# A change to a kernel

A Trainium2 kernel in raw Bass. Each change is traced through the code before it is run; then its result is given, and at the end why.

## The inputs

From the reference program:

~~~python
D_MODEL = 1024
BATCH = 1
SEQ = 256
DEPTH = 2
MEM_LEN = 256
HEAD_DIM = 64
LRU_WIDTH = 256
LRU_BLOCKS = 4
LRU_BLOCK = LRU_WIDTH // LRU_BLOCKS
CONV_WIDTH = 4
LRU_C = 8.0
FOX_HEADS = 8
FOX_WIDTH = FOX_HEADS * HEAD_DIM
RET_HEADS = 4
RET_WIDTH = RET_HEADS * HEAD_DIM
MIX_WIDTH = LRU_WIDTH + FOX_WIDTH + RET_WIDTH
SPLIT_SIZES = (LRU_WIDTH, LRU_WIDTH, FOX_WIDTH, FOX_WIDTH, FOX_WIDTH, FOX_HEADS, RET_WIDTH, RET_WIDTH, RET_WIDTH, RET_WIDTH)
IN_WIDTH = sum(SPLIT_SIZES)
CROSS_HEADS = 4
CROSS_HEAD_DIM = D_MODEL // CROSS_HEADS
D_FF = ((8 * D_MODEL + 3 * 256 - 1) // (3 * 256)) * 256
Q_BLOCK = 128
RET_CHUNK = 128
ROPE_THETA = 10000.0
EPS = 1e-6
DEPTH_2 = 1
D_MIX = D_MODEL
N_HEADS = 8
N_KV_HEADS = 2
D_ATTN = N_HEADS * HEAD_DIM
D_KV = N_KV_HEADS * HEAD_DIM
WINDOW = 128
BLOCK = 128
D_GMLP = D_MIX - D_ATTN
CHUNK = 128
N_GMLP_GROUPS = 8
GMLP_GROUP_DIM = D_GMLP // N_GMLP_GROUPS
D_IN = D_ATTN + 2 * D_KV + 2 * D_GMLP
N_EXPERTS = 16
CAPACITY_FACTOR = 2
def setup_inputs(seed=0):
    out = dict(first_inputs(seed))
    for name, value in second_inputs(seed + 1).items():
        if name != "x":
            out[name + "_2"] = value
    return out
def setup_inputs(seed=0):
    import zlib
    import numpy as np
    out = dict(_drawn_inputs(seed))
    spreads = {}
    factors = {'b_rg': 8.0,
     'b_ig': 8.0,
     'post_ffn_g': 3.208,
     'b_ada_2': 6.329,
     'norm_pre_mix_2': 3.564,
     'norm_post_mix_2': 4.075,
     'sink_2': 64.0,
     'sgu_ln_g_2': 21.609,
     'sgu_ln_b_2': 200.0,
     'b_s_2': 5.673,
     'norm_out_attn_2': 5.071,
     'norm_out_gmlp_2': 5.338,
     'norm_post_ffn_2': 4.462}
    for name, (base, spread) in spreads.items():
        noise = np.random.default_rng([zlib.crc32(name.encode()), seed]).standard_normal(out[name].shape)
        drawn = base * np.exp(spread * noise) if base else spread * noise
        out[name] = __import__('jax').numpy.asarray(drawn.astype(out[name].dtype))
    for name, factor in factors.items():
        out[name] = (out[name] * factor).astype(out[name].dtype)
    return out
~~~

## The kernel

This version passes the check below. Parts that the changes do not touch are left out, as marked.

~~~python
from contextlib import ExitStack
import math
import numpy as np
import concourse.bass as bass
from concourse import mybir
F32 = mybir.dt.float32
I32 = mybir.dt.int32
F32R = mybir.dt.float32r
ALU = mybir.AluOpType
ACT = mybir.ActivationFunctionType
AX = mybir.AxisListType
EPS = 1e-6
# ... lines 13 to 19 left out
    for _n, _k in (("pre_mix", 8), ("pre_cross", 8), ("pre_ffn", 8), ("conv_w", 8), ("conv_b", 2),
                   ("b_rg", 2), ("b_ig", 2), ("lam", 2)):
        _col(f"{_n}{_l}", _k)
# ... lines 23 to 28 stand in the diff
    c = np.zeros((128, NCONST), np.float32)
    p = np.arange(128)
    c[:, 0:128] = np.eye(128)
    c[:, C_MASK + 128:C_MASK + 256] = np.where(p[None, :] <= p[:, None], 0.0, NEG)
    gamma = np.log1p(-np.exp2(-5.0 - np.arange(4)))
    diff = p[None, :] - p[:, None]
    for h in range(4):
        own = np.where(diff >= 0, np.exp(gamma[h] * np.maximum(diff, 0)), 0.0) / 8
        c[:, C_DEC + 384 * h:C_DEC + 128 + 384 * h] = own
        c[:, C_DEC + 128 + 384 * h:C_DEC + 256 + 384 * h] = np.exp(gamma[h] * (diff + 128)) / 8
        c[:, C_DEC + 256 + 384 * h:C_DEC + 384 + 384 * h] = own
    for t in range(2):
        d = np.abs(128 * t + p[:, None] - np.arange(256)[None, :])
# ... lines 42 to 48 stand in the diff
class Signals:
    def __init__(self, nc, ctx):
        self.nc, self.ctx, self.sems, self.count, self.value, self.first = nc, ctx, {}, {}, {}, True
# ... lines 52 to 55 left out
    def up(self, family, *key, by=1):
        n = self.count[family] = self.count.get(family, 0) + by
        assert ((family, *key) not in self.value) if self.first else self.value[(family, *key)] == (family, n), (family, key)
        self.value[(family, *key)] = (family, n)
        return self.sem(family), by
    def step(self, family):
        self.count[family] = self.count.get(family, 0) + 1
        return self.sem(family), 1
# ... lines 64 to 67 left out
    def at(self, *name):
        family, n = self.value.get(name, (name[0], 1)) if self.first else self.value[name]
        return self.sem(family), n
# ... lines 71 to 75 left out
class Banks:
# ... lines 77 to 81 left out
    def take(self, name, hold):
        i = self.next % 4
        while i in self.held.values():
            i = (i + 1) % 4
        self.next = i + 1
        self.n[i] += 1
        self.uses[name] = (i, self.n[i])
        if hold:
            self.held[name] = i
        return i, self.n[i]
# ... lines 92 to 110 left out
class Beside:
# ... lines 112 to 115 left out
    def step(self, n=1):
        for _ in range(n):
            for jobs in self.lanes:
                if jobs:
                    try:
                        next(jobs[0])
                    except StopIteration:
                        jobs.pop(0)
# ... lines 124 to 133 stand in the diff
    return ap.rearrange("p a b -> p (a b)")
def two(ap):
    return ap.rearrange("p (a b) -> p a b", a=2)
def part(pair, *ix):
    return [x[ix] for x in pair]
def memory(nc, ctx):
    M = Memory()
    def sb(name, shape, dt=F32, at=ctx):
        return at.enter_context(nc.sbuf_tensor(name, shape, dt))
    M.PS = ctx.enter_context(nc.psum_tensor("PS", [128, 8, 512], F32))
# ... lines 144 to 150 stand in the diff
    J1 = C1[:, NCONST + 512:NCONST + 512 + 3584]
    M.ID = M.CST[:, 0:128]
    M.XN, M.GA = (N1[:, 2048 * i:2048 * i + 2048].rearrange("p (a b) -> p a b", a=2) for i in range(2))
    M.PP = [J1[:, 512 * i:512 + 512 * i] for i in range(3)]
    M.PQ = [J1[:, 1536 + 512 * i:2048 + 512 * i] for i in range(2)]
    M.JK = J1[:, 2560:3584]
    M.DG, M.D2, M.D3 = (M.JK[:, 256 * i:256 * i + 256] for i in range(1, 4))
    M.TEMP = [M.JK[:, 256 * i:256 * i + 256] for i in range(4)]
    M.SQ = M.JK[:, 256:768]
    M.PT = sb("PT", [128, PC["n"]])
    M.X = sb("X", [128, 2, 1024])
    M.WR = sb("WR", [128, 8, 16])
    M.T = sb("T", [128, 288])
    M.CSN = sb("CSN", [128, 4, 32])
    M.WF = sb("WF", [128, 8, 8])
    M.ONE = sb("ONE", [128, 8], F32R)
    M.FH, M.FL = (sb(n, [128, 64], F32R)[:, 0:64].rearrange("p (a b) -> p a b", a=8) for n in ("FH", "FL"))
    with ExitStack() as first:
        M.S = sb("S", [128, 10240], F32, first)
        M.BD = sb("BD", [128, 4, 128], F32, first)
        M.MEM = [sb(n, [128, 8, 256], F32R, first) for n in ("MEMh", "MEMl")]
        M.HT = [sb(n, [128, 8, 256], F32R, first) for n in ("HTh", "HTl")]
        M.W = sb("W", [128, 2048 * NW], F32, first)
        M.SLOT = [M.W[:, 2048 * i:2048 * i + 2048] for i in range(NW)]
        M.SLOT = M.SLOT[-1:] + M.SLOT[:-1]
        M.WH = [sb(f"WH{i}", [128, 2048], F32R, first) for i in (1, 0)][::-1]
# ... lines 177 to 183 stand in the diff
    M.WRG, M.FOLD, M.LC, M.LP = BD[:, 0:144], BD[:, 144:160], M.WF[:, :, :].rearrange("p a b -> p (a b)")[:, 0:16], M.DG
# ... lines 185 to 194 stand in the diff
        if len(shape) == 2:
# ... lines 196 to 202 stand in the diff
    M.LX = view(5120, 2, 259)
    M.RQ, M.RK, M.RV, M.RG = (view(6144 + 512 * i, 2, 256) for i in range(4))
    M.QR, M.KR, M.S1 = view(8192, 2, 256), view(8704, 2, 256), view(9216, 2, 256)
    M.R1, M.R2 = (v.rearrange("p (t h f) -> p t h f", t=2, h=4) for v in (M.DG, M.D2))
    M.ZF = [v[0:8, :] for v in (M.DG, M.D2, M.D3, M.JK[:, 0:256])]
    M.CN = M.MX[0][0:72, 6, :]
    M.ANG = M.S[:, 9728:9792].rearrange("p (t f) -> p t f", t=2)
# ... lines 210 to 215 stand in the diff
    M.AS = [M.AK[:, :, 32 * i:32 * i + 32] for i in range(4)]
    M.AW = [view(3072 + 2048 * i, 8, 256) for i in range(2)]
    M.K2, M.V2 = view(1024, 2, 256), view(1536, 2, 128)
    M.VG, M.UG = view(1792, 2, 512), view(2816, 2, 512)
    M.G1, M.G2 = view(3840, 2, 512), view(4864, 2, 512)
    M.WS, M.LN = view(5888, 8, 128), view(6912, 2, 512)
    M.AT, M.GM = view(7936, 2, 512), view(8960, 2, 512)
    M.HD = [view(4096 + 704 * i, 704) for i in range(2)]
    M.HH = [view(5504 + 704 * i, 22, 32) for i in range(2)]
    M.SG = [view(6912 + 256 * i, 256) for i in range(2)]
    M.R4 = view(7424, 2, 128)
    M.DN = [view(8192 + 1024 * i, 2, 512) for i in range(2)]
    M.small, at = {}, 0
    for name, n in (("mhalf", 1), ("warm", 1), ("zero", 1), ("ss4", 4), ("ms", 2), ("rs", 2), ("rs2", 2), ("spl", 4),
                    ("sp1", 4), ("sp2", 4), ("sp3", 4), ("sp4", 4), ("sp5", 4), ("hb", 8), ("cs", 8), ("MT", 32),
                    ("gs", 16), ("bf", 2), ("snk", 8), ("nmx", 16), ("mxx", 16), ("sms", 16), ("rcp", 16), ("esk", 16),
# ... lines 232 to 237 stand in the diff
    up, at, same, M = C.sig.up, C.sig.at, C.sig.same, C.M
    PS, HT, MX, MEM, X, S = M.PS, M.HT, M.MX, M.MEM, M.X, M.S
# ... lines 240 to 242 left out
    def take(name, hold=False):
        i, k = C.banks.take(name, hold)
        if k > 1:
            e.wait_ge(C.sig.sem(f"bank{i}"), k - 1)
        return PS[:, 4 + i, :]
    def free(*use):
        return C.free(use)
    def drop(name):
        C.banks.held.pop(name)
    def mm(o, l, r, start, stop):
        return e.matmul(o, l, r, start=start, stop=stop, skip_group_check=True)
# ... lines 254 to 263 left out
    def proj_t(name, l, n, src, to, off=0, norm=None):
        m, u = unit(name, l, "cols", n, off)
        ps = two(take(to, hold=True))
        for j in range(2):
            for k in range(8):
                if norm and j == 0:
                    e.wait_ge(*at("biased_low", k) if norm == ("mix2",) else at("lo", norm, k))
# ... lines 271 to 277 left out
    def proj_r(name, l, n, src, to, off=0):
        m, u = unit(name, l, "cols", n, off)
        ps = two(take(to, hold=True))
# ... lines 281 to 289 left out
    def y_unit(name, l, n, src, y, of=None, start=False, last=False):
# ... lines 291 to 324 left out
    def busy(name, n):
        use = ("busy", *name)
        ps = take(use)
        for _ in range(n):
            ins = mm(ps[:, 0:256], M.ID, M.CST[:, 0:256], True, True)
        ins.then_inc(*C.freed(*use))
# ... lines 331 to 371 left out
        ps, acc, ones = take(("ada", n)), products(i, M), M.CST[:, C_ONES:C_ONES + 128]
        if sec in (2, 5):
            ins = mm(ps[:, 0:256], ones, acc, True, True)
        elif sec in (3, 4):
# ... lines 376 to 634 left out
    def second():
# ... lines 636 to 665 left out
        def turned(h):
            P = M.PP[h % 3]
            e.wait_ge(*(at("pt_out", "second", h - 1) if h else at("yfree", "ffn", 1, 1, 0)))
            e.wait_ge(*at("exp", "second", h))
# ... lines 670 to 673 left out
            ins.then_inc(*up("pt", "second", h))
        def values(c):
            e.wait_ge(*(at("o2_out", 2 * c - 1) if c else at("yfree", "ffn", 1, 1, 1)))
            e.wait_ge(*at("pt_out", "second", 2 * c + 1))
# ... lines 678 to 684 left out
            ins.then_inc(*up("pv", "second", 2 * c + 1))
# ... lines 686 to 715 left out
        ps = take(("lc",))
        e.wait_ge(*at("wr"))
        e.wait_ge(*at("gs"))
# ... lines 719 to 742 left out
    def turn_x(t):
        e.wait_ge(*at("x", "mix2", t, 1))
# ... lines 745 to 750 left out
        ps = take(("lgp", t))
# ... lines 752 to 763 left out
    ps = take(("lg",))
    for t in range(2):
        e.wait_ge(*free("lgp", t))
        ins = mm(ps[:, 16 * t:16 * t + 16], M.LP[:, 128 * t:128 * t + 128], M.FOLD, True, True)
    ins.then_inc(*up("full", "lg"))
    aff = M.small["aff"]
    busy(("exp", 2), 3)
    ps = take(("aff_t",))
    e.wait_ge(*at("aff"))
# ... lines 773 to 794 stand in the diff
        i = place(C.loads)
        e.wait_ge(*at(f"b{i}", C.loads))
        C.loads += 1
        return M.BIG[i]
    def pair():
# ... lines 800 to 808 stand in the diff
        ins.then_inc(*up("chunk", C.loads - 1))
    def spare(name):
# ... lines 811 to 815 left out
    def turn_gates(ex):
        ps = spare(("sg", ex))
# ... lines 818 to 820 left out
        ins.then_inc(*up("full", "sg", ex))
    def scatter(ex, hf):
        e.wait_ge(*at(f"dn{hf}", ex))
        e.wait_ge(*free("sg", ex))
        for t in range(2):
            ps = spare(("scat", ex, hf, t))
            mm(ps, M.SG[ex % 2][:, 128 * t:128 * t + 128], M.DN[ex % 2][:, hf, :], True, True).then_inc(
                *up("full", "scat", ex, hf, t))
    def carry(ex, t):
        e.wait_ge(*at("hidden", ex, 1))
        for hf in range(2):
            e.wait_ge(*free("scat", ex - 1, hf, t))
            mm(PS[:, 2 * t + hf, :], M.ID, M.YA[:, t, 512 * hf:512 * hf + 512], True, False)
    def scatter_last(ex):
        e.wait_ge(*free("sg", ex))
        for t in range(2):
            for hf in range(2):
                if t == 0:
                    e.wait_ge(*at(f"dn{hf}", ex))
                mm(PS[:, 2 * t + hf, :], M.SG[ex % 2][:, 128 * t:128 * t + 128], M.DN[ex % 2][:, hf, :], False, True).then_inc(
# ... lines 841 to 855 left out
    def down(ex, i):
# ... lines 857 to 860 left out
        for hf in range(2):
# ... lines 862 to 873 left out
            elif i == 3:
                ins.then_inc(*up("down4", ex, 0))
        if i == 3:
            same(("down4", ex, 1), ("chunk", C.loads - 1))
# ... lines 878 to 895 stand in the diff
                        e.wait_ge(*at("hidden" if m else "gate", ex - 1, 1))
# ... lines 897 to 918 stand in the diff
                down(ex, i)
            for hf in range(2):
# ... lines 921 to 930 left out
def scalar_program(e, C):
    up, at, M, K = C.sig.up, C.sig.at, C.M, C.M.small
    PS, HT, MX, MEM, X = M.PS, M.HT, M.MX, M.MEM, M.X
    beside = Beside()
    step, now, free, freed = C.sig.step, C.sig.now, C.free, C.freed
# ... lines 936 to 941 left out
    def high(m):
# ... lines 943 to 945 left out
        e.activation(M.WH[m % 2][:, :], M.SLOT[m % NW], ACT.Copy).then_inc(*up("high", m))
# ... lines 947 to 962 left out
    def full(*use):
        e.wait_ge(*at("full", *use))
        i, _ = C.banks.uses[use]
        return PS[:, 4 + i, :]
# ... lines 967 to 972 left out
    def scaled(name, src=X, dst=M.XN1):
        for t in range(2):
            e.wait_ge(*at("rstd", name, t))
            e.activation(dst[:, t, 512:1024], src[:, t, 512:1024], ACT.Copy, scale=K["rs"][:, t:t + 1]).then_inc(
                *up("scaled_second", name, t))
    def turning(name, dst, first, chunks, gain):
        for k0 in range(0, chunks, 2):
            ps = two(full("turn", name, k0))
            for k in (k0, k0 + 1):
                g = 1.0 if gain is None else gain[:, k:k + 1]
                e.activation(dst[0][:, first + k, :], ps[:, k - k0, :], ACT.Identity, scale=g).then_inc(*up("hi", name, k))
# ... lines 984 to 991 left out
    def normed(name, gain):
        for k in range(8):
            e.wait_ge(*at("turned_in", *name, k % 4))
            if k >= 4:
                e.wait_ge(*at("lo", name, k - 4))
            e.activation(HT[0][:, k, :], two(PS[:, k % 4, :])[:, k // 4, :], ACT.Identity, scale=gain[:, k:k + 1]).then_inc(
# ... lines 998 to 1007 left out
    def post_squares(y, src=None):
        for t in range(2):
            for h in range(2):
# ... lines 1011 to 1014 left out
                e.activation(M.SQ, i, ACT.Square, scale=1.0 / 32, accum_out=K["ss4"][:, 2 * t + h:2 * t + h + 1]).then_inc(
                    *up("ysq", *y, t, h))
    def fill_out(l, kind, n):
        if kind == "k":
            e.activation(M.CK[:, 2 * n:2 * n + 2, :], two(full("k", l, n)), ACT.Copy).then_inc(*freed("k", l, n))
        else:
            e.activation(M.CV[:, :, 256 * n:256 * n + 256], two(full("v", l, n)), ACT.Copy).then_inc(*freed("v", l, n))
# ... lines 1022 to 1172 left out
        ps = two(full("rg", l))
        e.wait_ge(*at("rot", l, 0, 1))
        e.activation(M.S1, ps, ACT.Tanh, scale=0.5).then_inc(*up("rg_tanh", l))
# ... lines 1176 to 1257 left out
    e.activation(K["warm"], K["zero"], ACT.Square).then_inc(*step("act_step"))
# ... lines 1259 to 1276 left out
    def second():
# ... lines 1278 to 1280 left out
        for k0 in (0, 4):
            for k in (k0 + 2, k0 + 3):
                e.wait_ge(*at("turned_in", "mix2", k % 4))
                if k >= 4:
                    e.wait_ge(*at("biased_low", k - 4))
                e.activation(M.TEMP[k % 4], two(PS[:, k % 4, :])[:, k // 4, :], ACT.Identity, scale=K["gs"][:, k:k + 1],
                             bias=K["MT"][:, k:k + 1]).then_inc(*C.sig.step("act_step"))
            for k in range(k0, k0 + 4):
                e.wait_ge(*(now("act_step") if k % 4 > 1 else at("biased", k)))
                e.activation(HT[0][:, k, :], M.TEMP[k % 4], ACT.Copy).then_inc(*up("hi", ("mix2",), k))
        def q_out(n):
            e.activation(M.QT[:, 2 * n:2 * n + 2, :], two(full("q2", n)), ACT.Copy, scale=0.125).then_inc(*freed("q2", n))
        def scores(h):
            P = M.PP[h % 3]
            e.wait_ge(*at("nmx", "second", h))
# ... lines 1296 to 1298 left out
            e.activation(K["esk"][:, 2 * h:2 * h + 2], K["nmx"][:, 2 * h:2 * h + 2], ACT.Exp, bias=K["snk"][:, h:h + 1]).then_inc(
                *up("exp", "second", h))
        def turned(h):
            e.wait_ge(*at("pt", "second", h))
            if h >= 2:
                e.wait_ge(*at("pv", "second", h - 2))
            e.activation(M.PQ[h % 2], PS[:, 2, :], ACT.Copy).then_inc(*up("pt_out", "second", h))
            if h == 7:
                C.sig.same(("yfree", "heads2", 1, 0), ("pt_out", "second", h))
        def step(i, between=None, *args):
            if 2 <= i < 10:
                turned(i - 2)
            if between:
                between(*args)
            if i < 8:
                scores(i)
# ... lines 1315 to 1317 left out
        def gelu_square(name, n):
            y, t1, _ = gelu_views(name, n)
            e.activation(y, two(full(name + "g", n)), ACT.Copy).then_inc(*freed(name + "g", n))
# ... lines 1321 to 1324 left out
        def gelu_tanh(name, n):
            _, t1, t2 = gelu_views(name, n)
            e.wait_ge(*at("gelu_poly", name, n))
            e.activation(t2, t1, ACT.Tanh, scale=float(np.sqrt(2 / np.pi))).then_inc(*up("gelu_tanh", name, n))
# ... lines 1329 to 1331 left out
        ps = full("kv2")
        e.wait_ge(*at("k2"))
        e.activation(M.V2, two(ps[:, 256:512]), ACT.Copy).then_inc(*freed("kv2"))
# ... lines 1335 to 1347 left out
        def half_scaled(name, src, rs):
            e.wait_ge(*at("rstd", name, 0))
            e.activation(src[:, 0, :], src[:, 0, :], ACT.Copy, scale=rs[:, 0:1]).then_inc(*up("scaled_second", name, 0))
        e.wait_ge(*at("gated2", 0))
# ... lines 1352 to 1359 left out
        unit()
        unit()
# ... lines 1362 to 1401 stand in the diff
def vector_program(e, C):
    up, at, M, K = C.sig.up, C.sig.at, C.M, C.M.small
    PS, HT, MX, MEM, X = M.PS, M.HT, M.MX, M.MEM, M.X
    beside = Beside()
    now, free, freed, same = C.sig.now, C.free, C.freed, C.sig.same
# ... lines 1407 to 1412 left out
    def step():
        return C.sig.step("dve_step")
    def own():
        e.wait_ge(*now("dve_step"))
    def ts(o, i, s1, s2, o1, o2=None):
        return e.tensor_scalar(o, i, s1, None, o1) if o2 is None else e.tensor_scalar(o, i, s1, s2, o1, o2)
    def stt(o, a, s, b, o1, o2):
        return e.scalar_tensor_tensor(out=o, in0=a, scalar=s, in1=b, op0=o1, op1=o2)
    def low(m):
        i = m % 2
        e.wait_ge(*at("high", m))
        e.tensor_tensor(M.WL[i][:, :], M.SLOT[m % NW], M.WH[i][:, :].bitcast(F32),
                        ALU.subtract).then_inc(*up("low", m))
        done.add(m)
    def low_half(m, p):
        i, c = m % 2, slice(1024 * p, 1024 * p + 1024)
        e.wait_ge(*at("high", m))
        e.tensor_tensor(M.WL[i][:, c], M.SLOT[m % NW][:, c], M.WH[i][:, c].bitcast(F32),
                        ALU.subtract).then_inc(*(up("low", m) if p else up("low", m, "half")))
# ... lines 1432 to 1452 left out
    def full(*use):
        e.wait_ge(*at("full", *use))
        i, _ = C.banks.uses[use]
        return PS[:, 4 + i, :]
    def mean_square(name, ready, t, out):
        e.wait_ge(*ready)
        stt(K["ms"][:, t:t + 1], K["ss4"][:, 2 * t:2 * t + 1], EPS, K["ss4"][:, 2 * t + 1:2 * t + 2], ALU.add, ALU.add).then_inc(
            *up(out, *name, t))
    def norm_head(name, src=X, dst=M.XN1, together=False, between=None):
# ... lines 1462 to 1466 left out
        for t in range(2):
            if not together:
                mean_square((name,), at("sq", name, t, 1), t, "ms")
            e.wait_ge(*at("rstd", name, t))
            ts(dst[:, t, 0:512], src[:, t, 0:512], K["rs"][:, t:t + 1], None, ALU.mult).then_inc(*up("scaled_first", name, t))
    def normed(name, gain):
        for k in range(8):
            e.wait_ge(*at("hi", name, k))
            stt(HT[1][:, k, :], two(PS[:, k % 4, :])[:, k // 4, :], gain[:, k:k + 1], HT[0][:, k, :].bitcast(F32), ALU.mult, ALU.subtract).then_inc(
# ... lines 1476 to 1497 left out
    def post_norm(y, gain, src=None, tmp=M.TMP, between=None, before_sum=None):
        for t in range(2):
            if t and between:
                between()
            for h in range(2):
                if h:
                    mean_square(y, at("ysq", *y, t, 1), t, "pms")
                else:
                    e.wait_ge(*at("ysq", *y, t, 0))
                c = slice(512 * h, 512 * h + 512)
                i = PS[:, 2 * t + h, :] if src is None else src[:, t, c]
                g = gain[:, c]
                e.tensor_tensor(tmp[:, t, c], i, g, ALU.mult).then_inc(*up("yfree", *y, t, h))
            if t and before_sum:
                before_sum()
            e.wait_ge(*at("prs", *y, t))
            for h in range(2):
                c = slice(512 * h, 512 * h + 512)
                e.wait_ge(*at("yfree", *y, t, h))
                stt(X[:, t, c], tmp[:, t, c], K["rs2"][:, t:t + 1], X[:, t, c], ALU.mult, ALU.add).then_inc(*up("x", *y, t, h))
# ... lines 1518 to 1539 left out
        ps, sec, j = PS[:, 4 + i, :], n // 4, n % 4
# ... lines 1541 to 1550 left out
        stt(o, i, 1.0 if sec in (1, 4) else 0.0, b, ALU.add, ALU.add).then_inc(*freed("ada", n))
# ... lines 1552 to 1599 left out
        e.tensor_copy(K["amx"], K["posf"].bitcast(I32)).then_inc(*step())
# ... lines 1601 to 1667 left out
            e.tensor_tensor_scan(ZF[0], ZF[2], K["zero"][0:8, :].broadcast_to([8, 256]), 0.0, ALU.add, ALU.add).then_inc(*step())
# ... lines 1669 to 1723 left out
        ps = two(full("lx", l))
# ... lines 1725 to 1812 left out
        ps = two(full("rg", l))
# ... lines 1814 to 1911 left out
        ins = e.tensor_copy(M.ONE[64 * i:64 * i + 64, :], M.ID[0:64, 0:8])
# ... lines 1913 to 1929 left out
    def second():
        nonlocal here
        e.wait_ge(*free("ada", 23))
        e.tensor_tensor(K["gs"][:, 0:8], par("npm2", 0, 8), K["MT"][:, 8:16], ALU.mult)
        e.tensor_tensor(K["gs"][:, 8:16], par("npf2", 0, 8), K["MT"][:, 24:32], ALU.mult).then_inc(*up("gs"))
# ... lines 1935 to 1990 left out
        def gelu_out(name, n):
            y, _, t2 = gelu_views(name, n)
            e.wait_ge(*at("gelu_tanh", name, n))
            stt(y, t2, 1.0, y, ALU.add, ALU.mult).then_inc(*up("gelu", name, n))
# ... lines 1995 to 2004 left out
        def layer_norm():
            e.wait_ge(*at("ln_rs"))
            ts(K["rs"], K["rs"], 0.5, None, ALU.mult).then_inc(*step())
            own()
            for t in range(2):
                v = M.VG[:, t, :]
                ts(v, v, K["mv"][:, 2 * t:2 * t + 1], K["rs"][:, t:t + 1], ALU.subtract, ALU.mult).then_inc(*up("ln_c", t))
        unit()
        unit()
        e.wait_ge(*at("gb", "mix2"))
        e.tensor_tensor(M.GA[:, 0, :], M.GA[:, 0, :], M.GB, ALU.mult).then_inc(*up("ga_mix"))
        ps = full("kv2")
# ... lines 2017 to 2044 left out
        def spatial(t):
            ps = full("sgu", t)
            e.tensor_tensor(M.GM[:, t, :].rearrange("p (g c) -> p g c", g=8), ps.rearrange("p (g c) -> p g c", g=8),
                            par("b_s", 0, 8).unsqueeze(2).broadcast_to([128, 8, 64]), ALU.add).then_inc(*freed("sgu", t))
        def gated(t):
# ... lines 2050 to 2052 left out
            stt(o, o, 0.5, M.UG[:, t, :], ALU.mult, ALU.mult).then_inc(*up("gated2", t))
# ... lines 2054 to 2057 left out
        def half_scaled(name, src, rs):
            e.wait_ge(*at("rstd", name, 1))
            ts(src[:, 1, :], src[:, 1, :], rs[:, 1:2], None, ALU.mult).then_inc(*up("scaled_first", name, 1))
# ... lines 2061 to 2065 left out
        e.wait_ge(*at("gated2", 1))
# ... lines 2067 to 2074 left out
        ts(K["amx"][:, 0:1], K["ss4"][:, 1:2], 1.0 / 512, EPS, ALU.mult, ALU.add).then_inc(*up("ms", ("at",), 0))
        half_scaled(("at",), M.AT, K["rs"])
        e.tensor_copy(M.LC, full("lc")[:, 0:16]).then_inc(*freed("lc"))
        run_all(turning(("gm",), MX, 4, 4, par("nog2", 0, 4)))
        unit()
        run_all(turning(("at",), MX, 0, 4, par("noa2", 0, 4)))
# ... lines 2081 to 2086 stand in the diff
        unit()
        unit()
# ... lines 2089 to 2100 stand in the diff
            *freed("x_t", 1, a))
        if a == 0:
            mean_square((("exp",),), at("sq", ("exp",), 1, 1), 1, "ms")
    e.tensor_copy(M.LP[:, 128:256], full("lgp", 1)[:, 0:128]).then_inc(*freed("lgp", 1))
    lg, aff = full("lg"), K["aff"]
    for t in range(2):
        e.wait_ge(*at("rstd", ("exp",), t))
        c = slice(16 * t, 16 * t + 16)
        ins = stt(aff[:, c], lg[:, c], K["rs"][:, t:t + 1], M.LC, ALU.mult, ALU.add)
    ins.then_inc(*freed("lg"))
    e.wait_ge(*free("lg"))
# ... lines 2112 to 2118 stand in the diff
    for t in range(2):
# ... lines 2120 to 2127 stand in the diff
        e.max(m8, src).then_inc(*step())
        own()
        e.match_replace(wk, m8, src, -1.0).then_inc(*(step() if i else freed("aff_t")))
        if i:
            own()
        else:
# ... lines 2134 to 2157 stand in the diff
            o, g, u = M.HD[e2][:, 352 * hf:352 * hf + 352], PS[:, hf, 0:352], PS[:, 2 + hf, 0:352]
            e.wait_ge(*at("h_tanh", ex, hf))
            stt(o, o, 1.0, g, ALU.add, ALU.mult).then_inc(*up("gate", ex, hf))
            e.wait_ge(*at("gate", ex, hf))
            e.wait_ge(*at("gu", ex, 1))
            stt(o, o, 0.5, u, ALU.mult, ALU.mult).then_inc(*up("hidden", ex, hf))
        if ex >= 2:
# ... lines 2165 to 2170 stand in the diff
                e.tensor_copy(M.DN[e2][:, 1, :], PS[:, 5, :]).then_inc(*up("dn1", ex))
            for t in range(2 if ex < 15 else 0):
                o = M.YA[:, t, 512 * hf:512 * hf + 512]
                e.wait_ge(*at("full", "scat", ex, hf, t))
                i, _ = C.banks.uses[("scat", ex, hf, t)]
# ... lines 2176 to 2178 left out
                else:
                    e.wait_ge(*free("scat", ex - 1, hf, t))
# ... lines 2181 to 2183 left out
def gpsimd_program(e, C):
    up, at, M, K, D = C.sig.up, C.sig.at, C.M, C.M.small, C.D
    free = C.free
    def power(o, i, n):
        return e.tensor_tensor(o, i, K["mhalf"] if n == 1 else K["mhalf"].broadcast_to([128, n]), ALU.pow)
    def rstd(name, rs=K["rs"], ms=K["ms"]):
        for t in range(2):
            e.wait_ge(*at("ms", name, t))
            power(rs[:, t:t + 1], ms[:, t:t + 1], 1).then_inc(*up("rstd", name, t))
# ... lines 2193 to 2196 left out
    def gain(row, *to):
        e.dma_start(M.GB, row.broadcast_to([128, 1024])).then_inc(*up("gb", *to, by=16))
    e.memset(K["mhalf"], -0.5)
    e.memset(K["zero"], 0.0)
    e.memset(flat(M.BD[:, :, :]), 0.0).then_inc(*up("set"))
    e.wait_ge(*at("set"))
    for l in range(2):
        rstd(("mix", l))
        e.wait_ge(*at("lo", ("mix", l), 7))
        e.dma_start(M.WF[:, :, :], D["w_in"][l][:, 2048:2056].rearrange("(k p) n -> p k n", p=128)).then_inc(*up("wf", l, by=16))
        for g, wg in enumerate(("w_rg", "w_ig")):
            for c in range(2):
                for h in range(2):
                    key = (l,) if (g, c, h) == (1, 1, 1) else (l, g, c, h)
                    e.dma_start(M.BD[64 * h:64 * h + 64, 2 * g + c, 64 * h:64 * h + 64], D[wg][l, 2 * c + h]).then_inc(
                        *up("bd", *key, by=16))
        if l == 0:
            e.dma_start(M.WR[:, :, :], D["w_router_2"][0].rearrange("(p k) n -> p k n", k=8)).then_inc(*up("wr", by=16))
# ... lines 2215 to 2219 left out
        for n, (raw, res) in enumerate(((M.S1, M.RQ), (M.QR, M.RK))):
            x, o = (v.rearrange("p t (h s f) -> p t h s f", h=4, s=2) for v in (raw, res))
            e.wait_ge(*free("rk" if n else "rq", l))
            for s in range(2):
# ... lines 2224 to 2228 left out
                e.tensor_tensor(o[:, :, :, s], M.R1, M.R2, ALU.add if s else ALU.subtract).then_inc(*up("rot", l, n, s))
# ... lines 2230 to 2241 left out
        if l:
            e.wait_ge(*at("y", "cross", 1))
            for g in range(2):
                e.dma_start(M.GA[:, g, :], D["b_ada_2"][0:1, 2048 + 3072 * g:3072 + 3072 * g].broadcast_to([128, 1024])).then_inc(
# ... lines 2246 to 2251 left out
    e.dma_start(M.WS, D["w_st"]).then_inc(*up("ws", by=16))
    e.dma_start(M.LN[:, 0, :], D["sgu_ln_g_2"][0:1, :].broadcast_to([128, 512])).then_inc(*up("ln", 0, by=16))
    e.dma_start(M.LN[:, 1, :], D["sgu_ln_b_2"][0:1, :].broadcast_to([128, 512])).then_inc(*up("ln", by=16))
    e.wait_ge(*at("ln_ms"))
    power(K["rs"], K["ms"], 2).then_inc(*up("ln_rs"))
# ... lines 2257 to 2263 left out
    rstd(("gm",), K["rs2"])
    rstd(("at",), K["rs"], K["amx"])
    e.wait_ge(*at("full", "turn", ("gm",), 2))
# ... lines 2267 to 2283 stand in the diff
    up, at, same, M, K, D = C.sig.up, C.sig.at, C.sig.same, C.M, C.M.small, C.D
    units = C.units.all
    def load_unit(m):
# ... lines 2287 to 2293 left out
        e.dma_start(M.SLOT[m % NW].rearrange("p (a b) -> p a b", a=a),
                    src.rearrange("(k p) n -> p k n", p=128)).then_inc(*up(f"w{m % NW}", m, by=16))
# ... lines 2296 to 2300 left out
    for t in range(2):
        e.dma_start(M.X[:, t, :], D["x"][0, 128 * t:128 * t + 128, :]).then_inc(*up(f"x{t}", by=16))
        for h in range(2):
            same(("x", t, h), (f"x{t}",))
    e.dma_start(M.CST[:, 0:128], D["consts"][:, 0:128]).then_inc(*up("id", by=16))
    load_unit(0)
    e.dma_start(M.PT[:, :], D["params"]).then_inc(*up("par", by=16))
    e.dma_start(K["posf"].bitcast(I32), D["positions_t"]).then_inc(*up("sm", 0, by=16))
    e.dma_start(K["bf"][0:8, :], D["fox_b_t"]).then_inc(*up("sm", 1, by=16))
    e.dma_start(K["snk"], D["sink_2"].broadcast_to([128, 8])).then_inc(*up("sm", by=16))
# ... lines 2311 to 2313 left out
    e.dma_start(M.CST[:, 128:NCONST], D["consts"][:, 128:NCONST]).then_inc(*up("cst", by=16))
    for t in range(2):
        e.dma_start(M.XN[:, t, :], D["mem"][0, 128 * t:128 * t + 128, :]).then_inc(*up(f"mem{t}", by=16))
# ... lines 2317 to 2324 left out
    c, user = 0, {}
    def buffer():
        nonlocal c
# ... lines 2328 to 2333 stand in the diff
            lo, hi = M.PLACE[i]
            e.wait_ge(*at("full", "v", 1, 3))
            e.wait_ge(*at("full", "ug", 1))
            for m in range(n - NW, n):
                if 18944 + 2048 * ((m - 1) % NW) < hi and 18944 + 2048 * ((m - 1) % NW + 1) > lo:
                    e.wait_ge(*at("low", m))
            if hi > 29184:
                e.wait_ge(*at("y", "mix2"))
            elif hi > 27136:
                e.wait_ge(*at("unit", n - 2))
        user[i] = c
        c += 1
        return M.BIG[i], f"b{i}", c - 1
    for ex in range(16):
        for wname in ("w_gate_2", "w_up_2", "w_down_2"):
            w = D[wname][0, ex].rearrange("(p r) d -> p (r d)", p=128)
            for i in range(4):
                if c == EXTRA:
                    e.wait_ge(*at("full", "lg"))
                    e.wait_ge(*at("sq", ("exp",), 1, 1))
                    e.wait_ge(*at("ga_moe"))
# ... lines 2355 to 2369 stand in the diff
                if (ex, wname, i) == (15, "w_down_2", 3):
                    for j, piece in enumerate(PIECES):
                        lo, hi = 512 * piece[0], 512 * piece[-1] + 512
                        e.dma_start(buf[:, lo:hi], w[:, BIG * i + lo:BIG * i + hi]).then_inc(*up(f"piece{j}", 0, by=16))
                    continue
                e.dma_start(buf, w[:, BIG * i:BIG * i + BIG]).then_inc(*up(sem, key, by=16))
    for t in range(2):
        for h in range(2):
            e.wait_ge(*at("x", "moe", t, h))
            e.dma_start(out[0, 128 * t:128 * t + 128, 512 * h:512 * h + 512], M.X[:, t, 512 * h:512 * h + 512]).then_inc(
# ... lines 2380 to 2383 left out
        self.M, self.D, self.sig = M, D, sig
        self.banks, self.units = Banks(), Units()
    def free(self, *use):
        use = use[0] if len(use) == 1 and isinstance(use[0], tuple) else use
        i, k = self.banks.uses[use]
        return self.sig.sem(f"bank{i}"), k
    def freed(self, *use):
        i, _ = self.banks.uses[use]
        return self.sig.sem(f"bank{i}"), 1
def program(nc, D, out):
    with ExitStack() as ctx:
        C = Shared(memory(nc, ctx), D, Signals(nc, ctx))
# ... lines 2396 to 2401 left out
        C.sig.first, C.sig.count = False, {}
# ... lines 2403 to 2435 left out
        parts.append((eighths if s in (3, 4) else rows)(np.asarray(inputs["b_ada_2"])[0, 1024 * s:1024 * s + 1024]))
# ... lines 2437 to 2456 left out
~~~

## The check

Each version is built for the chip and then run in the instruction-level simulator with its race detector on. The run must end, and the outputs must be finite and agree with the reference within bounds. A version can fail by a data race, a semaphore race, a deadlock, NaN or inf, wrong values, a read of memory that it has not written, or a refusal by the build. The simulator fills memory that was never written with NaN and refuses most reads of bytes that still belong to an earlier tile.

## Change 1, to the kernel above

~~~diff
--- before.py
+++ after.py
@@ -23,6 +23,7 @@
 for _n, _k in (("mem", 8), ("npm2", 8), ("noa2", 4), ("nog2", 4), ("npf2", 8), ("b_ada", 48), ("b_s", 8),
                ("c", 8)):
     _col(_n, _k)
+PICKED = 1024.0
 C_ONES, C_FREQ, C_IOTA, C_MASK, C_DEC, C_DIST = 128, 256, 288, 320, 576, 2112
 NCONST = 2624
 def constants():
@@ -42,7 +43,7 @@
         c[:, C_DIST + 256 * t:C_DIST + 256 + 256 * t] = np.where(d <= 128, -d, -1e33)
     c[:, C_ONES:C_ONES + 128] = 1
     c[:, C_FREQ:C_FREQ + 32] = (10000.0 ** (-np.arange(32, dtype=np.float32) / np.float32(32))).astype(np.float32)
-    c[:, C_IOTA:C_IOTA + 32] = 1 + np.arange(32)
+    c[:, C_IOTA:C_IOTA + 32] = 1 + np.arange(32) - PICKED
     return c
 NW = 4
 BIG = 5632
@@ -124,10 +125,12 @@
     def finish(self, job):
         while any(job in jobs for jobs in self.lanes):
             self.step()
+GROUPS = ((0,), (1,), (2, 4, 6), (3, 5, 7))
 PIECES = ((0, 1, 2), (3, 4, 5, 6), (7, 8, 9), (10,))
-EXTRA = 6
+EXTRA = 7
+FIRST = (0, 6, 1, 2, 3, 4, 5)
 def place(c):
-    return c % 6 if c < EXTRA else (c - 1) % 6
+    return FIRST[c] if c < EXTRA else (c - EXTRA - 1) % 6
 class Memory:
     pass
 def flat(ap):
@@ -144,7 +147,7 @@
     with ExitStack() as dense:
         CN1 = sb("CN1", [128, NCONST + 512 + 3584 + 4096], F32, dense)
     sb("below", [128, NCONST + 4096 + 2048])
-    M.SEL = sb("SEL", [128, 2, 512], F32R)
+    M.SEL = sb("SEL", [128, 2, 512])
     sb("above", [128, 1024])
     C1, N1 = CN1[:, 0:NCONST + 4096], CN1[:, NCONST + 4096:NCONST + 8192]
     M.CST, M.AD = C1[:, 0:NCONST], [C1[:, NCONST + 256 * i:NCONST + 256 + 256 * i] for i in range(2)]
@@ -177,7 +180,7 @@
         M.WL = [sb(f"WL{i}", [128, 2048], F32R, first) for i in range(2)]
         M.MX = [sb(n, [128, 8, 256], F32R, first) for n in ("MXh", "MXl")]
     M.XS = sb("XS", [128, 8, 512])
-    M.XP = [sb(f"XP{i}", [128, 2, 1024], F32R) for i in range(2)]
+    sb("hidden", [128, 4096])
     HALF = sb("HALF", [128, BIG // 2])
     WB = sb("WB", [128, BIG * 5])
     BD = M.BD[:, :, :].rearrange("p a b -> p (a b)")
@@ -185,10 +188,12 @@
     M.HF = N1[:, 0:2048].rearrange("p (a b) -> p a b", a=8)
     M.YA = N1[:, 0:2048].rearrange("p (a b) -> p a b", a=2)
     M.W1 = N1[:, 2048:3072].rearrange("p (a b) -> p a b", a=4)
+    M.NID = BD[0:16, 160:176]
     M.PLACE = [(11008 + BIG * i, 11008 + BIG * i + BIG) for i in range(5)]
     M.PLACE.insert(1, None)
     M.BIG = [WB[:, BIG * i:BIG * i + BIG] for i in range(5)]
     M.BIG.insert(1, C1[:, 320:320 + BIG])
+    M.BIG.append(M.S[:, 0:BIG])
     M.HALVES = [CN1[:, 320 + BIG:320 + BIG + BIG // 2], HALF[:, :]]
     def view(a, *shape):
         v = M.S[:, a:a + math.prod(shape)]
@@ -196,7 +201,7 @@
             v = v.rearrange("p (a b) -> p a b", a=shape[0])
         return v
     M.GB = view(9216, 1024)
-    M.XN1, M.XE = view(7168, 2, 1024), view(2048, 2, 1024)
+    M.XN1 = view(7168, 2, 1024)
     M.QT, M.KT, M.V = view(0, 4, 256), view(1024, 4, 256), view(2048, 2, 512)
     M.XC, M.LY = view(3072, 2, 256), view(3584, 2, 256)
     M.A1, M.A2, M.A3, M.A4 = (view(4096 + 512 * i, 2, 256) for i in range(4))
@@ -210,6 +215,7 @@
     M.TURNS = M.S[:, 9792:9856].rearrange("p (t f) -> p t f", t=2)
     M.REST = M.S[:, 9856:9984].rearrange("p (s t f) -> p s t f", s=2, t=2)
     M.CQ, M.TMP = view(0, 8, 256), view(0, 2, 1024)
+    M.TMP2, M.XS0 = view(8192, 2, 1024), view(7680, 8, 32)
     M.CV, M.CK = M.XN, N1[:, 2048:4096].rearrange("p (a b) -> p a b", a=8)
     M.A = [view(512 * i, 2, 256) for i in range(2)]
     M.AK = view(2048, 8, 128)
@@ -232,6 +238,8 @@
                     ("st6", 12), ("mv", 4), ("s80", 8), ("s81", 8), ("s82", 8), ("s83", 8), ("s84", 8), ("posf", 2),
                     ("aff", 32), ("amx", 2), ("asm", 2)):
         M.small[name] = M.T[:, at:at + n]
+        if name == "nmx":
+            M.small["affs"] = M.T[:, at:at + 32]
         at += n
     return M
 def tensor_program(e, C):
@@ -773,22 +781,30 @@
     for t in range(2):
         ins = e.transpose(ps[0:16, 128 * t:128 * t + 128], aff[:, 16 * t:16 * t + 16], M.ID)
     ins.then_inc(*up("full", "aff_t"))
-    busy(("exp", 3), 12)
+    busy(("exp", 3), 11)
     ps = take(("pos_t",))
     e.wait_ge(*at("pos"))
     for t in range(2):
-        ins = e.transpose(ps[:, 16 * t:16 * t + 16], M.W1[0:16, 3, 128 * t:128 * t + 128], M.ID[0:16, 0:16])
+        for j, by in ((3, M.ID[0:16, 0:16]), (2, M.NID)):
+            ins = mm(ps[:, 16 * t:16 * t + 16], M.W1[0:16, j, 128 * t:128 * t + 128], by, j == 3, j == 2)
     ins.then_inc(*up("full", "pos_t"))
     busy(("exp", 4), 2)
-    def gather(k, name="xs", a=0, b=512):
-        ps = take((name, k))[:, a:b]
-        if name == "xs0" and k == 0:
+    def picked(ps, k, a, b):
+        for t in range(2):
+            ins = mm(ps, X[:, t, :].rearrange("p (q k) -> p k q", k=8)[:, k, :], M.SEL[:, t, a:b], t == 0, t == 1)
+        return ins
+    def gather_first(i):
+        ps = take(("xs0", i))
+        if i == 0:
+            e.wait_ge(*at("sel0"))
+        for k in GROUPS[i]:
+            ins = picked(ps[:, 32 * k:32 * k + 32], k, 0, 32)
+        ins.then_inc(*up("full", "xs0", i))
+    def gather(k):
+        ps = take(("xs", k))
+        if k == 0:
             e.wait_ge(*free("pos_t"))
-            e.wait_ge(*at("xp"))
-        for t in range(2):
-            for j in range(2):
-                ins = mm(ps, M.XP[j][:, t, :].rearrange("p (q k) -> p k q", k=8)[:, k, :], M.SEL[:, t, a:b], t == j == 0, t == j == 1)
-        ins.then_inc(*up("full", name, k))
+        picked(ps[:, 32:512], k, 32, 512).then_inc(*up("full", "xs", k))
     C.loads = 0
     rest = 0
     def chunk():
@@ -800,9 +816,6 @@
         if C.loads == EXTRA:
             C.loads += 1
             return M.HALVES
-        if C.loads == EXTRA + 1:
-            C.loads += 1
-            return M.BIG[0][:, 0:BIG // 2], M.BIG[0][:, BIG // 2:BIG]
         buf = chunk()
         return buf[:, 0:BIG // 2], buf[:, BIG // 2:BIG]
     def taken(ins):
@@ -878,18 +891,16 @@
     for ex in range(16):
         for m in range(2):
             if ex == m == 0:
-                gather(0, "xs0", 0, 32)
-                gather(1, "xs0", 0, 32)
+                for i in range(4):
+                    gather_first(i)
             for k in range(8):
                 if k % 2 == 0:
                     bufs = pair()
                 if C.loads - 1 == EXTRA:
                     e.wait_ge(*at(f"half{k % 2}"))
-                if C.loads - 1 == EXTRA + 1:
-                    e.wait_ge(*at(f"x{k % 2}", "half"))
                 if ex == m == 0:
-                    e.wait_ge(*free("xs" if k > 1 else "xs0", k))
-                if (ex, m) == (1, 0) and k < 2:
+                    e.wait_ge(*free("xs0", k if k < 2 else 2 + k % 2))
+                if (ex, m) == (1, 0):
                     e.wait_ge(*free("xs", k))
                 if k == 0:
                     if ex:
@@ -897,22 +908,17 @@
                     else:
                         e.wait_ge(*at("yfree", "mix2", m, 0))
                         e.wait_ge(*at("yfree", "mix2", m, 1))
-                lhs = M.XS[:, k, 32 * ex:32 * ex + 32]
+                lhs = M.XS[:, k, 32 * ex:32 * ex + 32] if ex else M.XS0[:, k, :]
                 for hf in range(2):
                     for q in range(4):
                         c0 = 704 * q + 352 * hf
                         ins = mm(PS[32 * q:32 * q + 32, 2 * m + hf, 0:352], lhs, bufs[k % 2][:, c0:c0 + 352], k == 0, k == 7)
                 if k % 2:
                     taken(ins)
-                    if ex == m == 0 and k < 7:
-                        gather(k + 1)
-                        gather(k + 2)
-                    if ex == m == 0 and k == 5:
-                        gather(0, "xs", 32, 512)
-                        gather(1, "xs", 32, 512)
-                elif ex == m == k == 0:
-                    ins.then_inc(*up("full", "half"))
             same(("gu", ex, m), ("chunk", C.loads - 1))
+        if ex == 0:
+            for k in range(8):
+                gather(k)
         turn_gates(ex)
         if ex < 15:
             for i in range(4):
@@ -1362,40 +1368,38 @@
         unit()
         post_squares(("mix2",))
     second()
-    def xp_high(t):
-        e.wait_ge(*at("rstd", ("exp",), t))
-        e.activation(M.XP[0][:, t, :], X[:, t, :], ACT.Copy, scale=K["rs"][:, t:t + 1]).then_inc(*up("xp_high", t))
     squares(("exp",), X, ("x", "mix2"), (0,))
     for a in range(2):
         e.activation(M.HF[:, 4 * a:4 * a + 4, 0:128], full("x_t", 0, a).rearrange("p (k s) -> p k s", k=4), ACT.Copy).then_inc(
             *freed("x_t", 0, a))
     squares(("exp",), X, ("x", "mix2"), (1,))
-    xp_high(0)
     e.activation(M.LP[:, 0:128], full("lgp", 0)[:, 0:128], ACT.Copy).then_inc(*freed("lgp", 0))
-    xp_high(1)
     e.wait_ge(*at("amx"))
     for t in range(2):
         o = K["aff"][:, 16 * t:16 * t + 16]
         ins = e.activation(o, o, ACT.Exp, bias=K["amx"][:, t:t + 1], accum_out=K["asm"][:, t:t + 1])
     ins.then_inc(*up("aexp"))
-    def xs_out(k, name="xs", a=0, b=512):
-        e.activation(M.XS[:, k, a:b], full(name, k)[:, a:b], ACT.Identity, scale=K["gs"][:, 8 + k:9 + k],
-                     bias=K["MT"][:, 16 + k:17 + k]).then_inc(*freed(name, k))
-    xs_out(0, "xs0", 0, 32)
-    for k in range(2, 8, 2):
-        xs_out(k)
-    xs_out(0, "xs", 32, 512)
+    def xs_out(k, o, i):
+        return e.activation(o, i, ACT.Identity, scale=K["gs"][:, 8 + k:9 + k], bias=K["MT"][:, 16 + k:17 + k])
+    for i in (0, 2):
+        ps = full("xs0", i)
+        for k in GROUPS[i]:
+            ins = xs_out(k, M.XS0[:, k, :], ps[:, 32 * k:32 * k + 32])
+        ins.then_inc(*freed("xs0", i))
     for ex in range(16):
-        ps = full("sg", ex)
-        if ex >= 2:
-            e.wait_ge(*at("full", "scat", ex - 2, 1, 1))
-        e.activation(M.SG[ex % 2], ps[:, 0:256], ACT.Copy).then_inc(*freed("sg", ex))
         if ex >= 2:
             e.wait_ge(*at("turned", ex - 2))
         e.wait_ge(*at("gu", ex, 0))
         for hf in range(2):
             e.activation(M.HD[ex % 2][:, 352 * hf:352 * hf + 352], PS[:, hf, 0:352], ACT.Tanh, scale=0.5).then_inc(
                 *up("h_tanh", ex, hf))
+        if ex == 0:
+            for k in range(0, 8, 2):
+                xs_out(k, M.XS[:, k, 32:512], full("xs", k)[:, 32:512]).then_inc(*freed("xs", k))
+        ps = full("sg", ex)
+        if ex >= 2:
+            e.wait_ge(*at("full", "scat", ex - 2, 1, 1))
+        e.activation(M.SG[ex % 2], ps[:, 0:256], ACT.Copy).then_inc(*freed("sg", ex))
         e.wait_ge(*at("down4", ex, 0))
         e.activation(M.DN[ex % 2][:, 0, :], PS[:, 4, :], ACT.Copy).then_inc(*up("dn0", ex))
     post_squares(("moe",))
@@ -2081,6 +2085,7 @@
         unit()
         e.wait_ge(*at("wr"))
         e.memset(M.WRG[:, 128:144], 0.0)
+        ts(M.NID, M.ID[0:16, 0:16], -PICKED, None, ALU.mult)
         e.tensor_reduce(M.FOLD, M.ID.rearrange("p (g e) -> p e g", g=4)[:, 0:16, :], AX.X, ALU.add)
         e.tensor_tensor(M.WRG[:, 0:128].rearrange("p (k e) -> p k e", k=8), M.WR[:, :, :],
                         K["gs"][:, 8:16].unsqueeze(2).broadcast_to([128, 8, 16]), ALU.mult).then_inc(*up("wrg"))
@@ -2089,12 +2094,8 @@
         e.wait_ge(*at("gb", "moe"))
         e.tensor_tensor(M.GA[:, 1, :], M.GA[:, 1, :], M.GB, ALU.mult).then_inc(*up("ga_moe"))
         e.wait_ge(*at("ga_mix"))
-        post_norm(("mix2",), M.GA[:, 0, :])
+        post_norm(("mix2",), M.GA[:, 0, :], tmp=M.TMP2)
     second()
-    def xp_low(t, h):
-        c = slice(512 * h, 512 * h + 512)
-        e.wait_ge(*at("xp_high", t))
-        return stt(M.XP[1][:, t, c], X[:, t, c], K["rs"][:, t:t + 1], M.XP[0][:, t, c].bitcast(F32), ALU.mult, ALU.subtract)
     mean_square((("exp",),), at("sq", ("exp",), 0, 1), 0, "ms")
     for a in range(2):
         e.tensor_copy(M.HF[:, 4 * a:4 * a + 4, 128:256], full("x_t", 1, a).rearrange("p (k s) -> p k s", k=4)).then_inc(
@@ -2112,7 +2113,6 @@
     e.tensor_reduce(K["amx"], aff.rearrange("p (t e) -> p t e", t=2), AX.X, ALU.max).then_inc(*step())
     own()
     ts(K["amx"], K["amx"], -1.0, None, ALU.mult).then_inc(*up("amx"))
-    xp_low(0, 0)
     e.wait_ge(*at("aexp"))
     e.reciprocal(K["asm"], K["asm"]).then_inc(*step())
     own()
@@ -2120,8 +2120,6 @@
         ins = ts(K["aff"][:, 16 * t:16 * t + 16], K["aff"][:, 16 * t:16 * t + 16], K["asm"][:, t:t + 1], None, ALU.mult)
     ins.then_inc(*up("aff"))
     wk, m8, msk, pos = M.W1[0:16, 0, :], M.W1[0:16, 1, 0:8], M.W1[0:16, 2, :], M.W1[0:16, 3, :]
-    xp_low(0, 1)
-    xp_low(1, 0)
     at_ = full("aff_t")[0:16, 0:256]
     for i in range(4):
         src = wk if i else at_
@@ -2134,24 +2132,30 @@
             e.wait_ge(*free("aff_t"))
     ts(msk, wk, 0.0, None, ALU.is_lt).then_inc(*step())
     own()
-    e.tensor_tensor_scan(pos, msk, K["zero"][0:16, :].broadcast_to([16, 256]), 0.0, ALU.add, ALU.add).then_inc(*step())
+    e.tensor_tensor_scan(pos, msk, K["zero"][0:16, :].broadcast_to([16, 256]), 0.0, ALU.add, ALU.add).then_inc(*up("pos"))
+    ps, iota = full("pos_t"), M.CST[:, C_IOTA:C_IOTA + 32]
+    for t in range(2):
+        ins = ts(M.SEL[:, t, 0:32], iota, ps[:, 16 * t:16 * t + 1], K["rs"][:, t:t + 1], ALU.is_equal, ALU.mult)
+    ins.then_inc(*up("sel0"))
+    for t in range(2):
+        sel = M.SEL[:, t, 32:512].rearrange("p (e c) -> p e c", e=15)
+        ins = e.tensor_tensor(sel, ps[:, 16 * t + 1:16 * t + 16].unsqueeze(2).broadcast_to([128, 15, 32]),
+                              iota.unsqueeze(1).broadcast_to([128, 15, 32]), ALU.is_equal)
+    ins.then_inc(*step())
+    e.reciprocal(K["amx"], K["rs"]).then_inc(*step())
     own()
-    e.tensor_tensor(pos, pos, msk, ALU.mult).then_inc(*up("pos"))
-    xp_low(1, 1).then_inc(*up("xp"))
-    ps = full("pos_t")
-    sel = [M.SEL[:, t, :].rearrange("p (e c) -> p e c", e=16) for t in range(2)]
     for t in range(2):
-        ins = e.tensor_tensor(sel[t], ps[:, 16 * t:16 * t + 16].unsqueeze(2).broadcast_to([128, 16, 32]),
-                              M.CST[:, C_IOTA:C_IOTA + 32].unsqueeze(1).broadcast_to([128, 16, 32]), ALU.is_equal)
+        ts(M.SEL[:, t, 32:512], M.SEL[:, t, 32:512], K["rs"][:, t:t + 1], None, ALU.mult)
+    for t in range(2):
+        ins = ts(K["affs"][:, 16 * t:16 * t + 16], aff[:, 16 * t:16 * t + 16], K["amx"][:, t:t + 1], None, ALU.mult)
     ins.then_inc(*freed("pos_t"))
-    e.wait_ge(*free("pos_t"))
-    def xs_out(k, name="xs", a=0, b=512):
-        ts(M.XS[:, k, a:b], full(name, k)[:, a:b], K["gs"][:, 8 + k:9 + k], K["MT"][:, 16 + k:17 + k], ALU.mult, ALU.add).then_inc(
-            *freed(name, k))
-    xs_out(1, "xs0", 0, 32)
-    for k in range(3, 8, 2):
-        xs_out(k)
-    xs_out(1, "xs", 32, 512)
+    def xs_out(k, o, i):
+        return ts(o, i, K["gs"][:, 8 + k:9 + k], K["MT"][:, 16 + k:17 + k], ALU.mult, ALU.add)
+    for i in (1, 3):
+        ps = full("xs0", i)
+        for k in GROUPS[i]:
+            ins = xs_out(k, M.XS0[:, k, :], ps[:, 32 * k:32 * k + 32])
+        ins.then_inc(*freed("xs0", i))
     for ex in range(16):
         e2 = ex % 2
         for hf in range(2):
@@ -2165,6 +2169,9 @@
             e.wait_ge(*at("hh_free", ex - 2))
         e.wait_ge(*at("hidden", ex, 1))
         e.transpose(M.HH[e2][:, :, :], M.HD[e2].rearrange("p (c u) -> p u c", u=22)).then_inc(*up("turned", ex))
+        if ex == 0:
+            for k in range(1, 8, 2):
+                xs_out(k, M.XS[:, k, 32:512], full("xs", k)[:, 32:512]).then_inc(*freed("xs", k))
         for hf in range(2):
             if hf:
                 e.wait_ge(*at("down4", ex, 1))
@@ -2267,17 +2274,15 @@
     gain(D["norm_post_ffn_2"][0:1, :], "moe")
     post_rstd(("mix2",))
     rstd(("exp",))
-    e.wait_ge(*at("aff"))
     e.wait_ge(*free("pos_t"))
-    e.wait_ge(*at("full", "xs", 1))
     for ex in range(16):
         if ex:
             e.wait_ge(*at("full", "sg", ex - 1))
         for t in range(2):
             c = 16 * t + ex
             ins = e.tensor_tensor(M.R4[:, t, :].rearrange("p (q c) -> p q c", q=4),
-                                  M.SEL[:, t, 32 * ex:32 * ex + 32].bitcast(F32).unsqueeze(1).broadcast_to([128, 4, 32]),
-                                  K["aff"][:, c:c + 1].unsqueeze(2).broadcast_to([128, 4, 32]), ALU.mult)
+                                  M.SEL[:, t, 32 * ex:32 * ex + 32].unsqueeze(1).broadcast_to([128, 4, 32]),
+                                  K["affs"][:, c:c + 1].unsqueeze(2).broadcast_to([128, 4, 32]), ALU.mult)
         ins.then_inc(*up("r4", ex))
     post_rstd(("moe",))
 def sync_program(e, C, out):
@@ -2328,6 +2333,9 @@
         i = place(c)
         if i in user:
             e.wait_ge(*at("chunk", user[i]))
+        elif i == 6:
+            e.wait_ge(*at("gated2", 1))
+            e.wait_ge(*at("pv", "second", 7))
         elif M.PLACE[i] is None:
             e.wait_ge(*at("o2_out", 7))
         else:
@@ -2355,15 +2363,6 @@
                     for h in range(2):
                         lo = BIG * i + BIG // 2 * h
                         e.dma_start(M.HALVES[h], w[:, lo:lo + BIG // 2]).then_inc(*up(f"half{h}", by=16))
-                    c += 1
-                    continue
-                if c == EXTRA + 1:
-                    lo = BIG * i
-                    e.wait_ge(*at("full", "half"))
-                    e.dma_start(M.BIG[0][:, 0:BIG // 2], w[:, lo:lo + BIG // 2]).then_inc(*up("x0", "half", by=16))
-                    e.wait_ge(*at("chunk", 0))
-                    e.dma_start(M.BIG[0][:, BIG // 2:BIG], w[:, lo + BIG // 2:lo + BIG]).then_inc(*up("x1", "half", by=16))
-                    user[0] = c
                     c += 1
                     continue
                 buf, sem, key = buffer()
~~~

### Trace

1. The hunks in order:
- `PICKED = 1024.0`, and the iota columns become 1+n-1024.
- `GROUPS`, `EXTRA` 6 to 7, `FIRST`, and a new `place`.
- `M.SEL` F32R to F32.
- `M.XP` (4096 columns) becomes the pad `hidden`.
- `M.NID = BD[0:16, 160:176]`, and `M.BIG` gains `M.S[:, 0:BIG]` as index 6.
- `XE` goes; `TMP2` (S 8192..10240) and `XS0` (S 7680..7936) come; `affs` aliases `nmx` and `mxx`.
- TensorE: `busy` 12 to 11, `pos_t` as two matmuls per t, gathers in fp32 from `X`, and the half-buffer for chunk 7 dropped.
- ScalarE: `xp_high` goes, `XS0` copies come, and `XS` and `SG` copies move behind the tanh.
- VectorE: writes `NID`, uses `tmp=M.TMP2`, makes `SEL` from `pos_t`, signals `sel0`, writes `affs`.
- GpSimd: fewer waits, reads `affs`.
- Sync: place 6 waits, and the `EXTRA + 1` branch goes.

2. Arithmetic of the selection. `pos` is now the bare running count 0..32. `pos_t` becomes pos·ID + msk·NID = pos - 1024·msk. A picked token holds 1..32 minus 1024, which equals one iota entry -1023..-992. An unpicked one holds 0..32 and matches none. All are small integers, exact in fp32. The accumulation group opens with `j == 3` as start and closes with `j == 2`. The second t starts again in the same bank at columns 16..31, and the first t's group is complete by then, so clearing its bits loses no data. The values are right if `NID` is intact.

3. Addresses, counted from the start of `S`. In the `first` stack: S 0..10240, BD 10240..10752 (4·128), MEM two of 2048 to 14848, HT to 18944, then W. The constant 18944 in the sync program agrees with W's start. After that stack closes, from the same origin: XS 0..4096, hidden 4096..8192, HALF 8192..11008 (BIG/2 = 2816), WB from 11008. `M.PLACE` begins at 11008, which agrees.

4. Place 6 is S 0..5632, loaded as c=1. Its waits are `gated2 1` and `pv second 7`. QT, KT/V, K2, V2, VG, UG, G1 and G2 lie there. `gated2` comes after the gelu and layer-norm users, and the attention reads precede `pv 7`. Readers of this chunk are k=2,3 of `gu(0,0)`. HD[0] (4096..4800) is written after `at("gu", 0, 0)`. XS (0..4096) is written after `full xs k`, whose gathers are issued after both gu passes. Later places are `(c-8)%6`, so 6 is never reused. This place is ordered.

5. `EXTRA` = 7 is the last up chunk, since gate takes c=0..3 and up c=4..7. c=8 goes to `(8-7-1)%6 = 0` and waits for chunk 0 through `user`. `HALVES[0]` is CN1 5952..8768; W1 begins at 6720+2048 = 8768, so they touch without overlapping. Iota at 288..320 lies below BIG[1]'s 320. The iota constants survive.

6. `TMP2` covers 8192..10240, including GB at 9216. VectorE reads GB into `ga_moe` before `post_norm`, whose wait for `prs` of t=0 (raised by GpSimd after a VectorE increment later than that read) comes before the t=1 write over GB. AT and GM are also under it, but `mix2`'s outputs come after their transposes. HALF is loaded only after `sq exp 1 1`, which needs the last `x mix2`, so TMP2's readers are finished. DN[0] and DN[1], at 8192..10240, are written after down products that follow `gu(0,1)` on TensorE. No fault lies here.

7. Who else lives under HALF? BD at 10240..10752 does. WRG is BD 0..144, FOLD 144..160, and the new NID 160..176, which is S-relative 10400..10416, partitions 0..15. HALF spans 8192..11008 on all 128 partitions, so it contains NID.

8. When is HALF written? At c == 7 the sync program waits for `at("full", "lg")`, `at("sq", ("exp",), 1, 1)` and `at("ga_moe")`, then issues both `dma_start(M.HALVES[h], ...)`. `full lg` protects FOLD, whose last read is the `lg` matmul, and WRG before it. In the passing code those were BD's last readers.

9. When is NID read? In `pos_t`: `mm(ps[:, 16 * t:...], M.W1[0:16, j, ...], by, ...)` with `by = M.NID`, after `at("pos")`. Between `lg` and `pos` lie the VectorE logits, the max, ScalarE's `aexp`, the reciprocal, the transposes, four max/match_replace rounds and the scan. TensorE reads NID long after `full lg` has fired.

10. Does any earlier sync wait close this? c=0..6 take places 0, 6, 1, 2, 3, 4, 5. Their waits are `full v`, `full ug`, `low m`, `unit n-2`, `y mix2`, `o2_out 7`, `gated2 1` and `pv 7`. None follows `pos`. `user` is empty for each of these places, so no chunk wait comes either. The three EXTRA waits also precede `pos`: `full lg` comes before the affinities, `sq` before rstd, and `ga_moe` before `post_norm`. TensorE in turn does not wait for `half1` before `pos_t`; that wait comes at `C.loads - 1 == EXTRA` in `gu(0,1)`. The DMA write and the matmul read of NID have no order in either direction.

11. Severity. The second half's DMA can land while the top-k rounds run. NID would then hold `w_up_2` values, and `pos_t` would match no iota, giving wrong routing. The detector sees the unordered pair on every schedule.

12. Remaining places. `affs` covers nmx and mxx, whose attention readers finished earlier. `amx` is rewritten after `aexp`, so ScalarE's bias read is over. GpSimd's `free pos_t` follows the last `affs` write, and both operands are SBUF. In `gather_first`, `sel0` covers the 32 columns; `gather` waits for `free pos_t`, behind the scaled SEL. SEL and X are both F32, and the last gather wait moved to (1,0) for XS. `XS0` at 7680..7936 lies above R4's end at 7680 and below HALF. The simulator-side bytes of `hidden` are never read under that name.

13. Forecast. The one fault found is the HALF load over NID, ordered after `lg` but not after `pos_t`. It is unconditional in the program, and a race report should precede any comparison of values. Wrong values would be the consequence where detection is absent.

Verdict before the run: it fails with a data race (chance of passing: 5 in 100).

### Result

The version failed with a data race.

~~~text
RaceCondition: Single-core race (core 0)
READ(BD) without proper synchronization with prior op WRITE(HALF) that updates s_half1 to 16, but this READ only waited on s_half1 >= 0. The prior op is SDMA packets on HWDGE queue of SP (qSPDynamicHW) engines 0,1,2,3,4,5,6,7,8,9,10,11,12,13,14,15 (#183 on engine 0).
Prior Instruction I-15301 :  SP DMACopy out=[dt.float32@HALF_set:[[2816, 128], [1, 2816]]] in=[dt.float32@in_w_up_2_set+19712:[[22528, 128], [1, 2816]]] queue=qSPDynamicHW mode=Copy oob_is_err=True cce_op=AluOpType.bypass single_packet=False ant_dge_precooked=True  update:S[s_half1]+=16
Current Instruction I-7278 :  PE Matmult out=[dt.float32@PS_set+3584:[[4096, 128], [1, 16]]] in=[dt.float32@BD_set+160:[[512, 16], [1, 16]], dt.float32@CN1_set+9280:[[10816, 16], [1, 128]]] start_tensor_calc=False stop_tensor_calc=True tile_size=(32, 128) tile_position=(0, 0) 
~~~

## Trying a fix

Step 10 found it: Matmult I-7278 reads `M.NID`, BD column 160, in `pos_t`, while DMACopy I-15301 fills HALF and raises `s_half1` to 16 unordered. The load must follow that last read; waiting for `full pos_t` supplies this without moving NID.

~~~diff
--- before.py
+++ after.py
@@ -2358,5 +2358,5 @@
             for i in range(4):
                 if c == EXTRA:
-                    e.wait_ge(*at("full", "lg"))
+                    e.wait_ge(*at("full", "pos_t"))
                     e.wait_ge(*at("sq", ("exp",), 1, 1))
                     e.wait_ge(*at("ga_moe"))
~~~

`full pos_t` is raised by TensorE after both NID products and is a later count of the semaphore that `full lg` uses, so WRG and FOLD stay covered. No deadlock follows: nothing before `pos_t` needs chunk 7, and TensorE first waits for a half in the second pass of expert 0. The load starts later. The remaining risk is a second fault hidden by the first, in the moved XS0, SEL or S buffers or in left-out lines. Chance of passing: 86 in 100.

The patched version passed the check.

The pass confirms that the race is gone and that nothing behind it fails this check; the patched version was not run on a chip. The patch cures the fault. It orders one load more than the race needs: both halves now wait for `pos_t`, though `HALVES[0]` does not cover NID. The loads queued behind them already came after `pos_t`, since the next one waits for `chunk` 0, which TensorE raises later. Keeping `full lg` before the halves and adding the wait for `pos_t` only before the load with `h == 1` would be narrower (not tried).

## Why change 1 failed

The rule that decides the case comes from the message and the code: a load into reused memory must be ordered after the last read of every operand that lies there. Before the change BD's last printed reader, `M.FOLD` in the `lg` matmul, was protected by the `full lg` wait.

A chip could be harmed: the Trainium skill's page "Trainium Architecture — The Big Picture" says that the engines run in parallel and synchronize only through semaphores, and no semaphore wait puts this load after this read. Weights landing early would spoil the -1024 mask (not run).

The trace in hindsight. The forecast was right, by the real cause. Steps 7 to 10 decided it, and recounting the addresses, chunk numbers and iota range confirms them.

The message settles the missing `half1` wait and the pair. The patched version settles, for this check, the doubts about place 6, `TMP2`, `affs` and the halves, since it keeps those lines, though it issues the halves later. Parts of steps 4, 6 and 12 rested on left-out readers. The wrong routing in step 11 was not run, and its words "on every schedule" go beyond the one run shown.

To carry over. When a new operand is carved from spare columns of a buffer whose stack has closed, compute its absolute range. Then check that every later allocation over that range is written only after the new operand's last read, not just after the old neighbours' last reads.
